# A change to a kernel

A Trainium2 kernel in raw Bass. Each change is traced through the code before it is run; then its result is given, and at the end why.

## The inputs

From the reference program:

~~~python
D_MODEL = 1024
BATCH = 1
SEQ = 512
DEPTH = 2
DEC_BATCH = 8
DEC_SEQ = 1
PAST_LEN = 512
PAGE_SIZE = 128
M_HEADS = 4
M_HEAD_DIM = 128
G_HEADS = 4
G_KEY_DIM = 64
G_VAL_DIM = 128
G_GATE_RANK = 16
G_GATE_TAU = 16.0
A_HEADS = 8
A_QK_DIM = 64
A_V_DIM = 128
CHUNK = 64
Q_BLOCK = 128
FFN_HIDDEN = 2816
CONV_WIDTH = 3
NORM_EPS = 1e-6
N_REC_LAYERS = (DEPTH + 1) // 2
N_ATT_LAYERS = DEPTH // 2
M_W = M_HEADS * M_HEAD_DIM
GK_W = G_HEADS * G_KEY_DIM
GV_W = G_HEADS * G_VAL_DIM
REC_IN_SIZES = (M_W, M_W, M_W, M_W, M_HEADS, M_HEADS, GK_W, GK_W, GV_W, GV_W, G_GATE_RANK)
REC_IN_W = sum(REC_IN_SIZES)
REC_OUT_W = M_W + GV_W
A_QK_W = A_HEADS * 2 * A_QK_DIM
A_V_W = A_HEADS * A_V_DIM
ATT_IN_W = 2 * A_QK_W + A_V_W
kernel_name = 'hybrid_mlstm_gla_diffattn_convffn_step'
~~~

The reference program's inputs, by name, type and shape:

~~~text
x_prompt: float32 [1, 512, 1024]
x_sample: float32 [8, 1, 1024]
state_mlstm_C: float32 [1, 8, 4, 128, 128]
state_mlstm_n: float32 [1, 8, 4, 128]
state_mlstm_m: float32 [1, 8, 4]
state_gla_S: float32 [1, 8, 4, 64, 128]
state_ffn_conv: float32 [2, 8, 2, 2816]
cache_k: float32 [1, 40, 128, 8, 128]
cache_v: float32 [1, 40, 128, 8, 128]
page_table: int32 [8, 4]
norm_mix_g: float32 [2, 1024]
norm_ffn_g: float32 [2, 1024]
rec_w_in: float32 [1, 1024, 3608]
rec_b_mgate: float32 [1, 8]
rec_w_gate_up: float32 [1, 16, 256]
rec_b_gate: float32 [1, 256]
rec_m_norm_g: float32 [1, 128]
rec_g_norm_g: float32 [1, 128]
rec_w_out: float32 [1, 1024, 1024]
att_w_in: float32 [1, 1024, 3072]
att_q_norm_g: float32 [1, 64]
att_k_norm_g: float32 [1, 64]
att_lambda_q1: float32 [1, 64]
att_lambda_k1: float32 [1, 64]
att_lambda_q2: float32 [1, 64]
att_lambda_k2: float32 [1, 64]
att_out_norm_g: float32 [1, 128]
att_w_out: float32 [1, 1024, 1024]
ffn_w_up: float32 [2, 1024, 2816]
ffn_w_gate: float32 [2, 1024, 2816]
ffn_conv_w: float32 [2, 3, 2816]
ffn_conv_b: float32 [2, 2816]
ffn_w_down: float32 [2, 2816, 1024]
~~~

## The kernel

This version passes the check below. Parts that the changes do not touch are left out, as marked.

~~~python
import math
from contextlib import ExitStack
import concourse.bass as bass
import numpy as np
from concourse import mybir
# ... lines 6 to 12 stand in the diff
FFN = 2816
FT = FFN // P
KD = FT // 2
PAGE, PAGES, POOL = 128, 4, 40
# ... lines 17 to 27 left out
S_OUT = 8
S_FFN = 2 * FT
S_DOWN = 16
RAW = 4
PHASES = [("rec_in", S_REC_IN, KT), ("rec_out", S_OUT, KT), ("ffn0", S_FFN, KT), ("down0", S_DOWN, KD),
          ("att_q", A_HEADS, KT), ("att_kv", 2 * A_HEADS, KT), ("att_out", S_OUT, KT), ("ffn1", S_FFN, KT), ("down1", S_DOWN, KD)]
FIRST_SLABS = [28, 0, 4, 8, 12]
HEAD_SLABS = [[13, 1, 5, 9, 24, 25], [14, 2, 6, 10, 26, 27], [15, 3, 7, 11, 16, 17], [18, 19, 20, 21, 22, 23]]
REC_TILES = FIRST_SLABS + sum(HEAD_SLABS, [])
PER_HEAD = len(HEAD_SLABS[0])
# ... lines 38 to 43 left out
PARAMS = [("g_mix0", KT), ("g_ffn0", KT), ("g_mix1", KT), ("g_ffn1", KT),
# ... lines 45 to 53 left out
    at, out = 0, {}
# ... lines 55 to 58 left out
class Steps:
    def __init__(self, sem, names):
        self.sem, self.names = sem, names.split()
        self.n = len(self.names)
    def at(self, name, r=0):
        return r * self.n + self.names.index(name) + 1
    def all(self, r):
        return r * self.n
def build(nc, a):
    F32, F32R, I32 = mybir.dt.float32, mybir.dt.float32r, mybir.dt.int32
    ALU, ACT, AX = mybir.AluOpType, mybir.ActivationFunctionType, mybir.AxisListType
    V, S, G, TE = nc.vector, nc.scalar, nc.gpsimd, nc.tensor
    ds = bass.ds
    ctx = ExitStack()
    with ctx:
        END = 229344
        def place(name, shape, dt=F32, at=None):
            size = 4 * int(np.prod(shape[1:]))
            size += -size % 32
            assert at[0] + size <= END, (name, at[0] + size)
            t = nc.alloc_sbuf_tensor_at(name, shape, dt, offset=at[0])
            at[0] += size
            return t
        def sem(name):
            return ctx.enter_context(nc.semaphore(name))
        hold = [16512]
# ... lines 85 to 88 left out
        one = place("one", [P, 1], at=hold)
        conv_end = place("conv_end", [P, FT, 2 + B], at=hold)
        raw = place("raw", [P, RAW, KD * P], at=hold)
        w_hi = place("w_hi", [P, 2, KD * P], F32R, at=hold)
# ... lines 93 to 101 stand in the diff
        sq = place("sq", [P, 2, NT], at=at)
        rstd = place("rstd", [P, NT], at=at)
        hn = place("hn", [P, 2, NT], at=at)
        at = [region]
        z = place("z", [P, 28, NT], at=at)
        gates = place("gates", [P, NT], at=at)
# ... lines 108 to 118 left out
        at = [work]
# ... lines 120 to 126 left out
        at = [work]
# ... lines 128 to 148 left out
        at = [region]
# ... lines 150 to 154 left out
        at = [region + 12 * NT * 4]
# ... lines 156 to 159 left out
        at = [rows_at]
# ... lines 161 to 163 left out
        at = [work]
        log_a = place("log_a", [P, G_PAIRS, NT], at=at)
# ... lines 166 to 171 left out
        g_g8 = place("g_g8", [P, 1], at=at)
# ... lines 173 to 180 stand in the diff
        pr = place("pr", [P, NT], at=[norm_at])
# ... lines 182 to 189 stand in the diff
        lam = place("lam", [P, 4], at=at)
# ... lines 191 to 193 left out
        ks = place("ks", [P, A_HEADS, B], at=at)
# ... lines 195 to 199 left out
        kraw = place("kraw", [P, NT], at=at)
# ... lines 201 to 210 left out
        vn = place("vn", [P, NT], at=at)
        at_t = place("at_t", [P, 2, T], at=at)
        sq3 = place("sq3", [P, 3, NT], at=at)
        rs3 = place("rs3", [P, 3, NT], at=at)
# ... lines 215 to 221 left out
        at = [pages_at]
# ... lines 223 to 228 left out
        ps = ctx.enter_context(nc.psum_tensor("ps", [P, 8, 512], F32))
        def p_(name, k=0, n=None):
            lo, hi = columns(PARAMS)[0][name]
            return par[:, lo + k:(hi if n is None else lo + k + n)]
        LATE_BANK = (0, 4, 2, 6, 0, 2, 4, 6)
        def c_(name):
            for table, t in ((CONSTS, cst), (CONSTS_REC, crec), (CONSTS_ATT, catt)):
                cols = columns(table)[0]
# ... lines 237 to 253 stand in the diff
        c_s_in, g_s_in = sem("c_s_in"), sem("g_s_in")
# ... lines 255 to 263 left out
        sP, sA = Steps(sem("sum_pe"), "sum"), Steps(sem("sum_act"), "lr rms")
        nA = Steps(sem("norm_act"), "lr rms hi0 hi1 hi2 hi3 hi4 hi5 hi6 hi7")
        nD = Steps(sem("norm_dve"), "n0 n1 lo0 n2 lo1 n3 lo2 n4 lo3 n5 lo4 n6 lo5 n7 lo6 lo7")
# ... lines 267 to 271 left out
        mA = Steps(sem("mlstm_act"), "ws wi e kt vt en abs abs_s sq lr rms")
# ... lines 273 to 278 left out
        lP = Steps(sem("decay_pe"), "up0 up1")
        lA = Steps(sem("decay_act"), "abs0 exp0 ln0 abs1 exp1 ln1")
        lD = Steps(sem("decay_dve"), "z0 lf0 z1 lf1")
        fA = Steps(sem("ffn_act"), "tail gelu hi")
        fD = Steps(sem("ffn_dve"), "u t0 t1 s1 t2 s0 scaled prod lo")
        dA = Steps(sem("gla_decay_act"), "same one near qe aend far kend")
        dD = Steps(sem("gla_decay_dve"), "bc near one qk_near far kend qk_far kd qd")
        gP = Steps(sem("gla_pe"), "nearA nearB far kdt nearC st oi os")
        gA = Steps(sem("gla_act"), "far kdt diag osc")
        gD = Steps(sem("gla_dve"), "n16 n8 n4 n2 n1 n0 s0 s1 s2 s3 kv ss")
# ... lines 289 to 295 left out
        oA = Steps(sem("gla_out_act"), "sq0 sq1 lr0 rms0 lr1 rms1 hi0 hi1")
# ... lines 297 to 300 left out
        aA = Steps(sem("att_act"), "sqq ex0 att0 ex1 sqk kr ex2 att1 ex3 att2 lrq rq vr att3 sqo se lrk rk lro ro vt orow")
# ... lines 302 to 310 left out
        bA = Steps(sem("first_act"), "sqs mask lrs rqs sqq turned kr sqk lrq rq lrk rk vr vt")
# ... lines 312 to 330 left out
        def _(sp):
# ... lines 332 to 406 left out
            load_phase("ffn1", (0, S_FFN // 4))
# ... lines 408 to 414 stand in the diff
                if is_a_wait(4 * i + (f + s - 3)):
                    pe.wait_ge(drained, 4 * i + (f + s - 3))
                for k in range(ks):
# ... lines 418 to 448 stand in the diff
                if groups > 2:
                    with pe.Fori(1, groups) as i:
                        group(i)
                elif groups == 2:
                    group(1)
                if n % 4:
                    group(groups, n % 4)
            def down(name, layer):
# ... lines 457 to 483 stand in the diff
            for n in range(len(FIRST_SLABS)):
                if n == 4:
                    pe.wait_ge(drained, 3)
                    wait(pe, gtD, "a")
# ... lines 488 to 499 stand in the diff
                    for c in range(NC_G):
                        ins = TE.transpose(ps[:, hh, c * P:(c + 1) * P], z[:, 20 + 2 * p + hh, c * P:(c + 1) * P], IDENT)
                ins.then_inc(vP.sem, 1)
            for h in range(M_HEADS):
                q, k, v = z[:, h, :], z[:, 4 + h, :], z[:, 8 + h, :]
                first = len(FIRST_SLABS) + PER_HEAD * h
# ... lines 506 to 547 left out
                TE.matmul(ps[:, 6, 0:B], ONES, nq[:, :], start=True, stop=True).then_inc(mP.sem, 1)
                part(4)
# ... lines 550 to 556 stand in the diff
            decay_up(1)
            pe.wait_ge(drained, S_REC_IN - 1)
            slab_part(S_REC_IN - 1, (S_REC_IN - 1) % 2, range(KT // 2), 2).then_inc(early_free, 1)
            wait(pe, lD, "z0")
# ... lines 561 to 563 left out
            def early(m, bank, step=1):
                n = F_OUT + m // 2
                pe.wait_ge(lo_split, n + 1)
                for t, (w_part, m_part) in enumerate(((w_hi, h_hi), (w_lo, h_hi), (w_hi, h_lo))):
                    if m == 0 and t == 2:
                        wait(pe, hD, "lo")
# ... lines 570 to 577 stand in the diff
                n = F_OUT + S_OUT // 2 + c // 2
                if ks[0] == 0:
                    pe.wait_ge(lo_split, n + 1)
                    if c >= 4:
# ... lines 582 to 600 stand in the diff
                    for n, lv in enumerate(levels):
                        for hh in range(2):
                            r = slice(64 * hh, 64 * hh + 64)
# ... lines 604 to 730 left out
            project("att_q", A_HEADS, done=1, rooted=1)
            pe.wait_ge(catt_in, 16)
# ... lines 733 to 739 stand in the diff
                    ins = TE.transpose(ps[:, 0, c * P:(c + 1) * P], vn[:, c * P:(c + 1) * P], IDENT)
                ins.then_inc(steps.sem, 1)
# ... lines 742 to 764 stand in the diff
                for c in range(2):
                    g = slice(64 * c, 64 * c + 64)
# ... lines 767 to 784 left out
            def page_values(h, steps):
                for j in range(PAGES):
                    pe.wait_ge(v_in[j], 16 * h + 16)
                    for g in range(4):
                        ins = TE.matmul(ps[32 * g:32 * g + 4, 6, 0:2 * P], s_sc[:, j, 4 * g:4 * g + 4],
                                        v_pages[:, j, 2 * P * g:2 * P * (g + 1)], start=j == 0, stop=j == PAGES - 1)
                ins.then_inc(steps.sem, 1)
            def head(h, u, first=False):
# ... lines 793 to 799 stand in the diff
                    if first:
# ... lines 801 to 873 left out
            f_out = FIRST["att_out"]
            def out_terms(s, g, ks, terms):
                for k in ks:
                    w = slice(k * P, (k + 1) * P)
# ... lines 878 to 884 stand in the diff
            score_rows(1, 0, 2, zP)
            wait(pe, aA, "vt", H - 1)
# ... lines 887 to 933 left out
            TE.matmul(ps[:, 7, 2 * P:2 * P + 64], ONES, s_r2[:, 0, :], start=True, stop=True).then_inc(tP.sem, 1)
            wait(pe, eD, "lo2")
            for s in range(2):
                out_terms(s, 0, range(KT - 1, KT), (0, 1, 2))
# ... lines 938 to 944 stand in the diff
            down("down1", 1)
        def walk(eng, name, split, drain):
            nk = dict((n, k) for n, _, k in PHASES)[name]
            total = dict((n, s) for n, s, _ in PHASES)[name]
            loops = (total - 2) // 4
            def step(i, s, left=2):
                if left >= 2:
                    split(name, i, s + 2, nk)
                else:
                    order = [n for n, _, _ in PHASES]
                    after = order.index(name) + 1
                    if after < len(PHASES):
                        split(order[after], 0, 1 - left, PHASES[after][2])
                drain(i, s)
            peeled = {"ffn0": 1, "ffn1": 1, "down0": loops}.get(name, loops if loops == 1 else 0)
            for n in range(4 * peeled):
                step(n // 4, n % 4)
            if loops > peeled:
                with eng.Fori(peeled, loops) as i:
                    for s in range(4):
                        step(i, s)
            for n in range(4 * loops, total):
                step(loops, n - 4 * loops, total - 1 - n)
        @block.scalar
        def _(act):
            LN_EXP = "natural_log_exp_and_others"
            def rsqrt(out, total, n, steps, ln, r=0):
                S.activation(out, total, ACT.Ln, bias=eps[:, :], scale=1.0 / n).then_inc(steps.sem, 1)
                wait(act, steps, ln, r)
                return S.activation(out, out, ACT.Exp, scale=-0.5)
# ... lines 975 to 980 left out
            def square(r, i, c):
                if c >= 2 or not isinstance(i, int) or i:
                    act.wait_ge(summed, 2 * i + (max(KT * r - 1, 0) + c - 1))
                xc = x[:, 2 * i + c, :] if isinstance(i, int) else x[:, ds(2 * i + c, 1), :].rearrange("p o t -> p (o t)")
# ... lines 985 to 994 left out
            def down_squares(name, r, gain):
                def drain(i, s):
                    if s % 2:
                        act.wait_ge(drained, 4 * i + (FIRST[name] + s + 1))
                        high(gain, 2 * i + s // 2)
                        square(r, i, s // 2)
# ... lines 1001 to 1011 stand in the diff
            def normed_high(i, s):
                n = 4 * i + s
                if 1 <= n <= KT // 2:
                    for c in (2 * n - 2, 2 * n - 1):
                        act.wait_ge(n_row, c + 1)
                        S.copy(n_hi[:, c, :], hn[:, c % 2, :]).then_inc(n_high, 1)
            def rec_step(n):
# ... lines 1019 to 1025 stand in the diff
                    split("rec_out", 0, n + 2 - S_REC_IN, KT)
# ... lines 1027 to 1037 left out
                        act.wait_ge(fD.sem, fD.at("s0", r))
                        S.activation(ge[:, :], cc[:, :], ACT.Gelu_apprx_tanh).then_inc(fA.sem, 1)
                    else:
                        act.wait_ge(fD.sem, fD.at("prod", r))
# ... lines 1042 to 1061 left out
            for n in range(2, len(FIRST_SLABS)):
                if n == 4:
                    wait(act, gtP, "acol")
                    S.copy(a_col[:, :, :], ps[:, 5, 0:4 * NC_M].rearrange("p (c h) -> p c h", h=4)).then_inc(gtA.sem, 1)
# ... lines 1066 to 1072 stand in the diff
                wait(act, lA, f"exp{p}")
                S.activation(ln_t[:, p, :], ln_t[:, p, :], ACT.Ln, bias=one[:, :]).then_inc(lA.sem, 1)
            for h in range(M_HEADS):
                first = len(FIRST_SLABS) + PER_HEAD * h
# ... lines 1077 to 1095 left out
                if h < M_HEADS - 1:
                    gate = (z[:, 12:14, :], z[:, 14, :], z[:, 15, :])[h]
# ... lines 1098 to 1107 left out
                if h == M_HEADS - 1:
                    size_of_decay(0)
                    log_of_decay(0)
                    S.copy(lev[:, len(LEVELS) + 1, :], z[:, 16, 0:T]).then_inc(dA.sem, 1)
                wait(act, mD, "hs2", h)
# ... lines 1113 to 1119 stand in the diff
            levels = lev[:, :, :].rearrange("p l t -> p (l t)")
            def same_time(p):
                wait(act, gP, "nearC", p - 1)
                S.copy(lev[:, len(LEVELS) + 1, :], z[:, 16 + p, 0:T]).then_inc(dA.sem, 1)
# ... lines 1124 to 1172 left out
            def sample_squares(p):
                wait(act, gP, "os", p)
                S.copy(g_os[:, :, :], ps[:, 5:7, 384:384 + B]).then_inc(gA.sem, 1)
                for hh in range(2):
                    S.activation(sq[:, hh, T:NT], ps[:, 5 + hh, 384:384 + B], ACT.Square, scale=Q_SCALE).then_inc(oA.sem, 1)
# ... lines 1178 to 1184 stand in the diff
                    S.copy(h_hi[:, 4 + 2 * p + hh, :], hn[:, hh, :]).then_inc(oA.sem, 1)
# ... lines 1186 to 1257 left out
            S.copy(mask_r, c_("causal")).then_inc(bA.sem, 1)
            wait(act, bP, "sqs")
            rsqrt(qs_t[:, :, :].rearrange("p h b -> p (h b)"), ps[:, 6, 0:64], A_QK, bA, "lrs").then_inc(bA.sem, 1)
            S.activation(sq3[:, 0, :], zq[:, 0, :], ACT.Square).then_inc(bA.sem, 1)
# ... lines 1262 to 1276 stand in the diff
            def row_exps(k, bank, steps):
                for c in range(2):
                    ins = S.activation(e_att[:, k % 2, c, 0:(k + 1) * P], ps[:, bank + c, 0:(k + 1) * P], ACT.Exp,
                                       bias=mx[:, k % 2, c:c + 1], scale=-1.0, accum_out=sm[:, k % 2, c:c + 1])
# ... lines 1281 to 1286 left out
            def head(h, u, i, h0):
# ... lines 1288 to 1293 left out
                def copy_t(k):
                    wait(act, aP, f"t{k}", h)
                    row_copy(k, aA)
                S.activation(sq3[:, 0, :], zq_of(h + 1), ACT.Square).then_inc(aA.sem, 1)
                n0 = F_KV + 2 * (h + 1)
                exps(0)
# ... lines 1300 to 1318 stand in the diff
                S.activation(sq3[:, 2, 0:T], ps[:, 5, :], ACT.Square).then_inc(aA.sem, 1)
# ... lines 1320 to 1326 stand in the diff
                S.copy(v_t2[:, 1 - u, :, :].rearrange("p c v -> p (c v)"), ps[:, 0, :]).then_inc(aA.sem, 1)
# ... lines 1328 to 1372 left out
            rsqrt(s_r2[:, 1, :], ps[:, 7, 2 * P:2 * P + 64], P, tA, "lr").then_inc(tA.sem, 1)
# ... lines 1374 to 1389 left out
        def _(dve):
# ... lines 1391 to 1395 left out
            def norm(gain):
                wait(dve, nA, "rms")
                def lo(c):
# ... lines 1399 to 1401 left out
                for c in range(KT):
                    if c >= 2:
                        wait(dve, nD, f"lo{c - 2}")
                    V.scalar_tensor_tensor(out=hn[:, c % 2, :], in0=x[:, c, :], scalar=p_(gain, c, 1), in1=rstd[:, :],
                                           op0=ALU.mult, op1=ALU.mult).then_inc(nD.sem, 1)
                    if c:
                        lo(c - 1)
                lo(KT - 1)
            def nothing(i, s):
                pass
            def low(r, gain, c):
                dve.wait_ge(x_hi, KT * (r - 1) + c + 1)
                V.scalar_tensor_tensor(out=h_lo[:, c, :], in0=x[:, c, :], scalar=p_(gain, c, 1), in1=h_hi[:, c, :].bitcast(F32),
                                       op0=ALU.mult, op1=ALU.subtract).then_inc(x_lo, 1)
            def out_drain(name, r, gain):
                def drain(i, s):
# ... lines 1418 to 1433 stand in the diff
            def q_drain(i, s):
                n = 4 * i + s
# ... lines 1436 to 1442 stand in the diff
                            dve.wait_ge(n_low, c - 1)
                        V.scalar_tensor_tensor(out=hn[:, c % 2, :], in0=x[:, c, :], scalar=p_("g_mix1", c, 1), in1=rstd[:, :],
# ... lines 1445 to 1449 left out
            def ffn(layer):
                name = f"ffn{layer}"
                cw, cb, cs = (columns(PARAMS)[0][f"{n}{layer}"][0] for n in ("conv_w", "conv_b", "conv_s"))
                def drain(i, s):
# ... lines 1454 to 1459 left out
                    if s % 2 == 0:
                        dve.wait_ge(slab_done, 4 * i + (FIRST[name] + s + 1))
                        if not isinstance(i, int) or i:
# ... lines 1463 to 1469 stand in the diff
                        dve.wait_ge(fD.sem, fD.at("t0", r))
                        V.scalar_tensor_tensor(out=cc[:, 0:T], in0=u[:, 1:1 + T], scalar=col(cw, FT), in1=cc[:, 0:T],
                                               op0=ALU.mult, op1=ALU.add).then_inc(fD.sem, 1)
                        V.scalar_tensor_tensor(out=cc[:, T:NT], in0=col(cs, B, B, 2 * B), scalar=col(cw, FT),
                                               in1=cc[:, T:NT], op0=ALU.mult, op1=ALU.add).then_inc(fD.sem, 1)
                        dve.wait_ge(fD.sem, fD.at("s1", r))
                        V.scalar_tensor_tensor(out=cc[:, 0:T], in0=u[:, 0:T], scalar=col(cw), in1=cc[:, 0:T],
                                               op0=ALU.mult, op1=ALU.add).then_inc(fD.sem, 1)
                        V.scalar_tensor_tensor(out=cc[:, T:NT], in0=col(cs, 0, B, 2 * B), scalar=col(cw),
                                               in1=cc[:, T:NT], op0=ALU.mult, op1=ALU.add).then_inc(fD.sem, 1)
                    else:
                        dve.wait_ge(fA.sem, fA.at("gelu", r))
# ... lines 1482 to 1488 stand in the diff
                        lo = a_lo[:, ds(m, 1), :] if not isinstance(m, int) else a_lo[:, m:m + 1, :]
                        hi = a_hi[:, ds(m, 1), :] if not isinstance(m, int) else a_hi[:, m:m + 1, :]
                        V.tensor_tensor(lo, pr[:, :].rearrange("p (o t) -> p o t", o=1), hi.bitcast(F32),
                                        ALU.subtract).then_inc(fD.sem, 1)
# ... lines 1493 to 1537 left out
            def cols_(ap, n):
# ... lines 1539 to 1545 stand in the diff
                V.scalar_tensor_tensor(out=log_a[:, p, :], in0=log_a[:, p, :], scalar=0.0, in1=ln_t[:, p, :], op0=ALU.min,
                                       op1=ALU.subtract).then_inc(lD.sem, 1)
            def running(p):
                wait(dve, lD, f"lf{p}")
# ... lines 1550 to 1552 left out
            for h in range(M_HEADS):
                q, k, v, gate = z[:, h, :], z[:, 4 + h, :], z[:, 8 + h, :], z[:, 12 + h, :]
# ... lines 1555 to 1673 left out
            def early_drain(m, bank, step=1):
                if m % 2:
                    dve.wait_ge(slab_done, F_OUT + m // 2 + 1)
# ... lines 1677 to 1687 stand in the diff
                marks = c_("near").rearrange("p (n t) -> p n t", t=WIDE)
# ... lines 1689 to 1781 left out
            def late_drain(c):
                if c % 2:
                    dve.wait_ge(slab_done, F_OUT + S_OUT // 2 + c // 2 + 1)
                else:
# ... lines 1786 to 1792 stand in the diff
                late_drain(2 * s)
# ... lines 1794 to 2044 left out
            wait(dve, tA, "hi")
            V.tensor_tensor(n_lo[:, :, T:NT], s_o2[:, :].rearrange("p (b h) -> p h b", b=B), n_hi[:, :, T:NT].bitcast(F32),
# ... lines 2047 to 2053 stand in the diff
                return G.tensor_tensor(out, a_, row.unsqueeze(2).to_broadcast([P, B, n]), ALU.mult)
# ... lines 2055 to 2227 left out
    last = np.zeros((w.shape[0], P), w.dtype)
# ... lines 2229 to 2233 left out
    before = (i[:, None] <= i[None, :])
    lo = i < 64
# ... lines 2236 to 2269 left out
           "b_gate": feature_tiles(v["rec_b_gate"][0]), "g_m": v["rec_m_norm_g"][0][:, None],
# ... lines 2271 to 2280 left out
        up, gate = slabs(v["ffn_w_up"][layer]), slabs(v["ffn_w_gate"][layer])
# ... lines 2282 to 2319 left out
    s1 = o["o_conv_s1"].transpose(0, 3, 2, 1).reshape(2, B, FFN)
# ... lines 2321 to 2329 left out
~~~

## The check

Each version is built for the chip and then run in the instruction-level simulator with its race detector on. The run must end, and the outputs must be finite and agree with the reference within bounds. A version can fail by a data race, a semaphore race, a deadlock, NaN or inf, wrong values, a read of memory that it has not written, or a refusal by the build. The simulator fills memory that was never written with NaN and refuses most reads of bytes that still belong to an earlier tile.

## Change 1, to the kernel above

~~~diff
--- before.py
+++ after.py
@@ -6,7 +6,8 @@
 P = 128
 D_MODEL, T, B = 1024, 512, 8
 NT = T + B
-HALF = NT // 2
+HALF = 256
+SPLIT = ((0, HALF), (HALF, NT))
 KT = D_MODEL // P
 M_HEADS, G_PAIRS, A_HEADS, A_QK = 4, 2, 8, 64
 G_KEY = 64
@@ -93,9 +94,9 @@
         w_lo = place("w_lo", [P, 2, KD * P], F32R, at=hold)
         pages_at = hold[0]
         k_pages = place("k_pages", [P, PAGES, D_MODEL], at=[pages_at])
-        h_hi = place("h_hi", [P, KT, NT], F32R, at=hold)
-        v_pages = place("v_pages", [P, PAGES, D_MODEL], at=[hold[0]])
-        h_lo = place("h_lo", [P, KT, NT], F32R, at=hold)
+        v_pages = place("v_pages", [P, PAGES, D_MODEL], at=[pages_at + 4 * KT * NT])
+        h_both = place("h_both", [P, 2, KT, NT], F32R, at=hold)
+        h_lo, h_hi = h_both[:, 0, :, :], h_both[:, 1, :, :]
         region = hold[0]
         norm_at = END - 5 * 4 * NT
         at = [norm_at]
@@ -173,8 +174,8 @@
         assert at[0] <= norm_at, (at[0], norm_at)
         ln_t = g_h
         at = [region]
-        a_hi = place("a_hi", [P, FT, NT], F32R, at=at)
-        a_lo = place("a_lo", [P, FT, NT], F32R, at=at)
+        a_both = place("a_both", [P, 2, FT, NT], F32R, at=at)
+        a_lo, a_hi = a_both[:, 0, :, :], a_both[:, 1, :, :]
         ub = place("ub", [P, 2, 2 + NT], at=at)
         cc = place("cc", [P, NT], at=at)
         ge = place("ge", [P, NT], at=at)
@@ -182,8 +183,8 @@
         ssum = ge[:, :]
         assert at[0] <= norm_at, (at[0], norm_at)
         at = [region]
-        n_hi = place("n_hi", [P, KT, NT], F32R, at=at)
-        n_lo = place("n_lo", [P, KT, NT], F32R, at=at)
+        n_both = place("n_both", [P, 2, KT, NT], F32R, at=at)
+        n_lo, n_hi = n_both[:, 0, :, :], n_both[:, 1, :, :]
         zq = place("zq", [P, A_HEADS, NT], at=at)
         catt = place("catt", [P, columns(CONSTS_ATT)[1]], at=at)
         ptab = place("ptab", [1, B * PAGES], I32, at=at)
@@ -237,17 +238,33 @@
                 if name in cols:
                     return t[:, cols[name][0]:cols[name][1]]
         def half(bank, h):
-            return ps[:, bank + h, 0:HALF]
+            return ps[:, bank + h, 512 - HALF:512] if h == 0 else ps[:, bank + h, 0:NT - HALF]
         def pair(bank):
-            return ps[:, bank:bank + 2, 0:HALF]
-        def two(ap):
-            return ap.rearrange("p (a t) -> p a t", a=2)
+            return ps[:, bank:bank + 2, :].rearrange("p a t -> p (a t)")[:, 512 - HALF:512 - HALF + NT]
+        def part_of(g):
+            return slice(*SPLIT[g])
+        def low_sum(bank):
+            return ps[:, bank, 0:HALF]
+        def weight_tile(bank, w_h, w_l, both, k, start, stop):
+            lo, hi = 0, 1
+            for g in range(2):
+                for n, (w_part, m) in enumerate(((w_h, hi), (w_h, lo), (w_l, hi))):
+                    ins = TE.matmul(half(bank, g), w_part, both[:, m, k, part_of(g)], start=start and n == 0, stop=stop and n == 2)
+            return ins
+        def wide_tile(bank, w_h, w_l, both, k, start, stop):
+            lo, hi = 0, 1
+            TE.matmul(ps[:, bank, :].rearrange("p (m t) -> p m t", m=2), w_h, both[:, :, k, 0:HALF], start=start, stop=False)
+            TE.matmul(half(bank, 0), w_l, both[:, hi, k, 0:HALF], start=False, stop=stop)
+            for n, (w_part, m) in enumerate(((w_h, hi), (w_h, lo), (w_l, hi))):
+                ins = TE.matmul(half(bank, 1), w_part, both[:, m, k, HALF:NT], start=start and n == 0, stop=stop and n == 2)
+            return ins
         IDENT, ONES = c_("ident"), c_("ones")
         F_OUT = FIRST["rec_out"]
         landed = [sem(f"landed{i}") for i in range(RAW)]
         hi_split, lo_split = sem("hi_split"), sem("lo_split")
         slab_done = sem("slab_done")
         drained = sem("drained")
+        low_down = sem("low_down")
         x_in, par_in = [sem("x_in0"), sem("x_in1")], sem("par_in")
         crec_in, catt_in, ptab_in = sem("crec_in"), sem("catt_in"), sem("ptab_in")
         outs = sem("outs")
@@ -408,7 +425,7 @@
             load_phase("down1", (0, S_DOWN // 4))
         @block.tensor
         def _(pe):
-            def multiply(name, hi, lo, i, s, bank, k_at, ks, first, last, ready=None, w_at=0, signal=True, free=None):
+            def multiply(name, both, i, s, bank, k_at, ks, first, last, ready=None, w_at=0, signal=True, free=None, tile=weight_tile):
                 f = FIRST[name]
                 buf = (f + s) % 2
                 pe.wait_ge(lo_split, 4 * i + (f + s + 1))
@@ -418,31 +435,26 @@
                     if ready is not None:
                         pe.wait_ge(*ready(w_at + k))
                     w = slice((w_at + k) * P, (w_at + k + 1) * P)
-                    for h in range(2):
-                        for w_part, m_part in ((w_hi, hi), (w_hi, lo), (w_lo, hi)):
-                            start = first and k == 0 and w_part is w_hi and m_part is hi
-                            stop = last and k == ks - 1 and w_part is w_lo
-                            ins = TE.matmul(half(bank, h), w_part[:, buf, w],
-                                            m_part[:, k_at + k, h * HALF:(h + 1) * HALF], start=start, stop=stop)
+                    ins = tile(bank, w_hi[:, buf, w], w_lo[:, buf, w], both, k_at + k, first and k == 0, last and k == ks - 1)
                     if free is not None and k < ks - 1:
                         ins.then_inc(free, 1)
                 if signal:
                     ins.then_inc(slab_done, 1)
             def first_slab(name, r, bank):
                 ready = lambda k: (x_lo, KT * (r - 1) + k + 1)
-                multiply(name, h_hi, h_lo, 0, 0, 0, 0, KT - 1, True, False, ready, signal=False)
+                multiply(name, h_both, 0, 0, 0, 0, KT - 1, True, False, ready, signal=False)
                 pe.wait_ge(summed, KT * r + KT - 1)
                 for g in range(2):
-                    ins = TE.matmul(half(bank, g), ONES, ssum[:, g * HALF:(g + 1) * HALF], start=True, stop=True)
+                    ins = TE.matmul(half(bank, g), ONES, ssum[:, part_of(g)], start=True, stop=True)
                 ins.then_inc(sP.sem, 1)
-                multiply(name, h_hi, h_lo, 0, 0, 0, KT - 1, 1, False, True, ready, w_at=KT - 1)
-            def project(name, n, done=0, hi=h_hi, lo=h_lo, last_tiles=None, rooted=None):
+                multiply(name, h_both, 0, 0, 0, KT - 1, 1, False, True, ready, w_at=KT - 1)
+            def project(name, n, done=0, both=h_both, last_tiles=None, rooted=None):
                 def group(i, slabs=4):
                     for s in range(slabs):
                         if not (isinstance(i, int) and 4 * i + s < done):
                             if rooted is not None and isinstance(i, int) and 4 * i + s == done + 1:
                                 wait(pe, sA, "rms", rooted)
-                            multiply(name, hi, lo, i, s, 2 * s, 0, KT, True, True,
+                            multiply(name, both, i, s, 2 * s, 0, KT, True, True,
                                      free=last_tiles if isinstance(i, int) and 4 * i + s == n - 1 else None)
                 groups = n // 4
                 group(0)
@@ -457,27 +469,23 @@
                 with pe.Fori(0, S_DOWN // 4) as i:
                     for s in range(4):
                         wait(pe, fD, "lo", layer * FT + (KD * (s % 2 + 1) - 1))
-                        multiply(name, a_hi, a_lo, i, s, 4 * (s // 2), KD * (s % 2), KD, s % 2 == 0, s % 2 == 1)
-            def slab_part(n, buf, ks, bank, hi=h_hi, lo=h_lo):
+                        multiply(name, a_both, i, s, 4 * (s // 2), KD * (s % 2), KD, s % 2 == 0, s % 2 == 1, tile=wide_tile)
+            def slab_part(n, buf, ks, bank, both=h_both):
                 if ks[0] == 0:
                     pe.wait_ge(lo_split, n + 1)
                 for k in ks:
                     w = slice(k * P, (k + 1) * P)
-                    for g in range(2):
-                        for w_part, m_part in ((w_hi, hi), (w_hi, lo), (w_lo, hi)):
-                            ins = TE.matmul(half(bank, g), w_part[:, buf, w], m_part[:, k, g * HALF:(g + 1) * HALF],
-                                            start=k == 0 and w_part is w_hi and m_part is hi,
-                                            stop=k == KT - 1 and w_part is w_lo)
+                    ins = weight_tile(bank, w_hi[:, buf, w], w_lo[:, buf, w], both, k, k == 0, k == KT - 1)
                 if KT - 1 in ks:
                     ins.then_inc(slab_done, 1)
                 return ins
             def norm(bank):
                 pe.wait_ge(summed, KT - 1)
                 for h in range(2):
-                    TE.matmul(half(bank, h), ONES, ssum[:, h * HALF:(h + 1) * HALF], start=True, stop=False)
+                    TE.matmul(half(bank, h), ONES, ssum[:, part_of(h)], start=True, stop=False)
                 pe.wait_ge(squared, KT)
                 for h in range(2):
-                    ins = TE.matmul(half(bank, h), ONES, sq[:, (KT - 1) % 2, h * HALF:(h + 1) * HALF], start=False, stop=True)
+                    ins = TE.matmul(half(bank, h), ONES, sq[:, (KT - 1) % 2, part_of(h)], start=False, stop=True)
                 ins.then_inc(nP.sem, 1)
             pe.wait_ge(par_in, 32)
             norm(6)
@@ -488,12 +496,12 @@
                     for c in range(NC_M):
                         ins = TE.transpose(ps[:, 5, 4 * c:4 * c + 4], a_row[0:4, c * P:(c + 1) * P], IDENT[0:4, 0:4])
                     ins.then_inc(gtP.sem, 1)
-                multiply("rec_in", h_hi, h_lo, 0, n, 2 * (n % 4), 0, KT, True, True,
+                multiply("rec_in", h_both, 0, n, 2 * (n % 4), 0, KT, True, True,
                          (lambda k: (nD.sem, nD.at(f"lo{k}"))) if n == 0 else None)
             def decay_up(p):
                 for n in range(2):
                     ins = TE.matmul(half(6 * p, n), c_("w_gate_up")[64:80, p * P:(p + 1) * P],
-                                    gates[64:80, n * HALF:(n + 1) * HALF], start=True, stop=True)
+                                    gates[64:80, part_of(n)], start=True, stop=True)
                 ins.then_inc(lP.sem, 1)
             def v_chunks(p):
                 for hh in range(2):
@@ -550,7 +558,7 @@
                 wait(pe, mA, "sq", h)
                 wait(pe, mD, "kv", h)
                 for n in range(2):
-                    ins = TE.matmul(half(4, n), ONES, sq[:, 0, n * HALF:(n + 1) * HALF], start=True, stop=True)
+                    ins = TE.matmul(half(4, n), ONES, sq[:, 0, part_of(n)], start=True, stop=True)
                 ins.then_inc(mP.sem, 1)
                 if h < M_HEADS - 1:
                     part(5)
@@ -570,8 +578,8 @@
                     for k in range(KT // 2):
                         w = slice((m % 2 * 4 + k) * P, (m % 2 * 4 + k + 1) * P)
                         for g in range(2):
-                            ins = TE.matmul(ps[:, bank + step * g, 0:HALF], w_part[:, n % 2, w],
-                                            m_part[:, k, g * HALF:(g + 1) * HALF], start=t == 0 and k == 0,
+                            ins = TE.matmul(half(bank + (step - 1) * g, g), w_part[:, n % 2, w],
+                                            m_part[:, k, part_of(g)], start=t == 0 and k == 0,
                                             stop=t == 2 and k == KT // 2 - 1)
                 ins.then_inc(slab_done if m % 2 else early_done, 1)
             def late(c, ks):
@@ -582,19 +590,14 @@
                         pe.wait_ge(drained, F_OUT + (1, 3, 3, 4)[c - 4])
                 for k in ks:
                     w = slice((c % 2 * 4 + k) * P, (c % 2 * 4 + k + 1) * P)
-                    for g in range(2):
-                        for w_part, m_part in ((w_hi, h_hi), (w_hi, h_lo), (w_lo, h_hi)):
-                            ins = TE.matmul(half(LATE_BANK[c], g), w_part[:, n % 2, w],
-                                            m_part[:, 4 + k, g * HALF:(g + 1) * HALF],
-                                            start=k == 0 and w_part is w_hi and m_part is h_hi,
-                                            stop=k == KT // 2 - 1 and w_part is w_lo)
+                    ins = weight_tile(LATE_BANK[c], w_hi[:, n % 2, w], w_lo[:, n % 2, w], h_both, 4 + k, k == 0, k == KT // 2 - 1)
                     if c == S_OUT - 1 and k < KT // 2 - 1:
                         ins.then_inc(tile_free, 1)
                 if KT // 2 - 1 in ks:
                     ins.then_inc(slab_done if c % 2 else late_done, 1)
             def sums_of(bank, hh):
                 for n in range(2):
-                    ins = TE.matmul(half(bank, n), ONES, sq[:, hh, n * HALF:(n + 1) * HALF], start=True, stop=True)
+                    ins = TE.matmul(half(bank, n), ONES, sq[:, hh, part_of(n)], start=True, stop=True)
                 ins.then_inc(oP.sem, 1)
             def near_levels(p, levels, at_bank):
                 for c in range(NC_G):
@@ -733,7 +736,7 @@
             HALVES = c_("ones_half")
             def sums(bank, n, steps):
                 for g in range(2):
-                    ins = TE.matmul(half(bank, g), HALVES, sq3[:, n, g * HALF:(g + 1) * HALF], start=True, stop=True)
+                    ins = TE.matmul(half(bank, g), HALVES, sq3[:, n, part_of(g)], start=True, stop=True)
                 ins.then_inc(steps.sem, 1)
             def v_rows(steps):
                 for c in range(4):
@@ -742,23 +745,23 @@
             slab = FIRST["att_kv"]
             pe.wait_ge(drained, FIRST["att_q"] + 5)
             pe.wait_ge(n_low, KT)
-            slab_part(slab, slab % 2, range(KT // 2), 0, n_hi, n_lo)
+            slab_part(slab, slab % 2, range(KT // 2), 0, n_both)
             pe.wait_ge(drained, slab)
             wait(pe, lamD, "prod")
             TE.matmul(ps[:, 5, 0:2], ONES[0:64, :], lam[0:64, 0:2], start=True, stop=True).then_inc(lamP.sem, 1)
             wait(pe, bA, "sqs")
             TE.matmul(ps[:, 6, 0:64], HALVES, qs_r[:, :, :].rearrange("p h b -> p (h b)"), start=True,
                       stop=True).then_inc(bP.sem, 1)
-            slab_part(slab, slab % 2, range(KT // 2, KT), 0, n_hi, n_lo)
+            slab_part(slab, slab % 2, range(KT // 2, KT), 0, n_both)
             wait(pe, bD, "qs")
             wait(pe, lamA, "exp")
             TE.transpose(ps[0:64, 5, 0:P], qs[:, :, :].rearrange("p h b -> p (h b)"), IDENT).then_inc(bP.sem, 1)
             wait(pe, bA, "sqq")
             sums(2, 0, bP)
-            slab_part(slab + 1, (slab + 1) % 2, range(KT // 2), 6, n_hi, n_lo)
+            slab_part(slab + 1, (slab + 1) % 2, range(KT // 2), 6, n_both)
             wait(pe, bA, "sqk")
             sums(4, 1, bP)
-            slab_part(slab + 1, (slab + 1) % 2, range(KT // 2, KT), 6, n_hi, n_lo)
+            slab_part(slab + 1, (slab + 1) % 2, range(KT // 2, KT), 6, n_both)
             wait(pe, bA, "vr")
             v_rows(bP)
             def score_rows(u, i, bank, steps):
@@ -793,7 +796,7 @@
                 n = FIRST["att_kv"] + 2 * (h + 1)
                 bufs = (FIRST["att_kv"] % 2, (FIRST["att_kv"] + 1) % 2)
                 def part(s, k0, k1):
-                    slab_part(n + s, bufs[s], range(k0, k1), 0, n_hi, n_lo)
+                    slab_part(n + s, bufs[s], range(k0, k1), 0, n_both)
                 def scores(i):
                     score_rows(u, i, 2, aP)
                 def turn(i):
@@ -878,7 +881,7 @@
                     for t in terms:
                         w_part, m_part = ((w_hi, n_hi), (w_lo, n_hi), (w_hi, n_lo))[t]
                         ins = TE.matmul(half(2 * s, g), w_part[:, (f_out + s) % 2, w],
-                                        m_part[:, k, g * HALF:(g + 1) * HALF],
+                                        m_part[:, k, part_of(g)],
                                         start=k == 0 and t == 0, stop=k == KT - 1 and t == 2)
                 return ins
             wait(pe, aD, "kn", H - 1)
@@ -938,7 +941,7 @@
             wait(pe, tD, "lo")
             for s in range(2):
                 out_terms(s, 1, range(KT), (0, 1, 2)).then_inc(slab_done, 1)
-            project("att_out", S_OUT, done=2, hi=n_hi, lo=n_lo)
+            project("att_out", S_OUT, done=2, both=n_both)
             pe.wait_ge(drained, FIRST["ffn1"] - 1)
             first_slab("ffn1", 3, 4)
             project("ffn1", S_FFN, done=1, rooted=2)
@@ -1001,11 +1004,11 @@
                 return drain
             def root(r, bank):
                 wait(act, sP, "sum", r - 1)
-                rsqrt(two(rstd[:, :]), pair(bank), D_MODEL, sA, "lr", r - 1).then_inc(sA.sem, 1)
+                rsqrt(rstd[:, :], pair(bank), D_MODEL, sA, "lr", r - 1).then_inc(sA.sem, 1)
             def norm(bank):
                 wait(act, nP, "sum")
                 wait(act, small, "eps")
-                rsqrt(two(rstd[:, :]), pair(bank), D_MODEL, nA, "lr").then_inc(nA.sem, 1)
+                rsqrt(rstd[:, :], pair(bank), D_MODEL, nA, "lr").then_inc(nA.sem, 1)
                 for c in range(KT):
                     wait(act, nD, f"n{c}")
                     S.copy(h_hi[:, c, :], hn[:, c % 2, :]).then_inc(nA.sem, 1)
@@ -1019,7 +1022,7 @@
                 act.wait_ge(slab_done, n + 1)
                 out = gates[:, :] if REC_TILES[n] == 28 else z[:, REC_TILES[n], :]
                 bank = 2 * (n % 4) if n < len(FIRST_SLABS) else 2
-                S.copy(two(out), pair(bank)).then_inc(drained, 1)
+                S.copy(out, pair(bank)).then_inc(drained, 1)
                 if n + 2 < S_REC_IN:
                     split("rec_in", 0, n + 2, KT)
                 else:
@@ -1066,7 +1069,7 @@
                 rec_step(n)
             def size_of_decay(p):
                 wait(act, lP, f"up{p}")
-                S.activation(two(ln_t[:, p, :]), pair(6 * p), ACT.Abs, bias=p_("b_gate", p, 1)).then_inc(lA.sem, 1)
+                S.activation(ln_t[:, p, :], pair(6 * p), ACT.Abs, bias=p_("b_gate", p, 1)).then_inc(lA.sem, 1)
             def log_of_decay(p):
                 wait(act, lA, f"abs{p}")
                 S.activation(ln_t[:, p, :], ln_t[:, p, :], ACT.Exp, scale=-1.0).then_inc(lA.sem, 1)
@@ -1113,7 +1116,7 @@
                 S.activation(sq[:, 0, :], h_head[:, :], ACT.Square).then_inc(mA.sem, 1)
                 rec_step(first + 4)
                 wait(act, mP, "ssq", h)
-                rsqrt(two(rstd[:, :]), pair(4), P, mA, "lr", h).then_inc(mA.sem, 1)
+                rsqrt(rstd[:, :], pair(4), P, mA, "lr", h).then_inc(mA.sem, 1)
                 if h < M_HEADS - 1:
                     rec_step(first + 5)
             TAU = 1.0 / 16.0
@@ -1178,7 +1181,7 @@
             def roots(p):
                 for hh, bank in ((0, 3), (1, 5)):
                     wait(act, oP, f"ssq{hh}", p)
-                    rsqrt(two(sq[:, hh, :]), pair(bank), P, oA, f"lr{hh}", p).then_inc(oA.sem, 1)
+                    rsqrt(sq[:, hh, :], pair(bank), P, oA, f"lr{hh}", p).then_inc(oA.sem, 1)
             def output_highs(p):
                 for hh in range(2):
                     wait(act, oD, f"mix{hh}", p)
@@ -1262,15 +1265,15 @@
             wait(act, bP, "turn")
             S.copy(q_turned, ps[0:64, 5, 0:P]).then_inc(bA.sem, 1)
             act.wait_ge(slab_done, F_KV + 1)
-            S.copy(two(kraw[:, :]), pair(0)).then_inc(bA.sem, 1)
-            S.activation(two(sq3[:, 1, :]), pair(0), ACT.Square).then_inc(bA.sem, 1)
+            S.copy(kraw[:, :], pair(0)).then_inc(bA.sem, 1)
+            S.activation(sq3[:, 1, :], pair(0), ACT.Square).then_inc(bA.sem, 1)
             wait(act, bP, "ssq")
-            rsqrt(two(rs3[:, 0, :]), pair(2), A_QK, bA, "lrq").then_inc(bA.sem, 1)
+            rsqrt(rs3[:, 0, :], pair(2), A_QK, bA, "lrq").then_inc(bA.sem, 1)
             split("att_kv", 0, 2, KT)
             wait(act, bP, "ssk")
-            rsqrt(two(rs3[:, 1, :]), pair(4), A_QK, bA, "lrk").then_inc(bA.sem, 1)
+            rsqrt(rs3[:, 1, :], pair(4), A_QK, bA, "lrk").then_inc(bA.sem, 1)
             act.wait_ge(slab_done, F_KV + 2)
-            S.copy(two(vn[:, :]), pair(6)).then_inc(bA.sem, 1)
+            S.copy(vn[:, :], pair(6)).then_inc(bA.sem, 1)
             wait(act, bP, "vtr")
             S.copy(v_t2[:, 0, :, :].rearrange("p c v -> p (c v)"), ps[:, 0, :]).then_inc(bA.sem, 1)
             split("att_kv", 0, 3, KT)
@@ -1300,19 +1303,19 @@
                 copy_t(0)
                 exps(1)
                 act.wait_ge(slab_done, n0 + 1)
-                S.activation(two(sq3[:, 1, :]), pair(0), ACT.Square).then_inc(aA.sem, 1)
-                S.copy(two(kraw[:, :]), pair(0)).then_inc(aA.sem, 1)
+                S.activation(sq3[:, 1, :], pair(0), ACT.Square).then_inc(aA.sem, 1)
+                S.copy(kraw[:, :], pair(0)).then_inc(aA.sem, 1)
                 exps(2)
                 copy_t(1)
                 exps(3)
                 copy_t(2)
                 split("att_kv", i, 2 * (h0 + 2), KT)
                 wait(act, aP, "ssq", h)
-                rsqrt(two(rs3[:, 0, :]), pair(6), A_QK, aA, "lrq", h).then_inc(aA.sem, 1)
+                rsqrt(rs3[:, 0, :], pair(6), A_QK, aA, "lrq", h).then_inc(aA.sem, 1)
                 act.wait_ge(slab_done, n0 + 2)
                 act.wait_ge(vn_out, 16 * (h + 1))
                 wait(act, aG, "vs", h)
-                S.copy(two(vn[:, :]), pair(0)).then_inc(aA.sem, 1)
+                S.copy(vn[:, :], pair(0)).then_inc(aA.sem, 1)
                 copy_t(3)
                 split("att_kv", i, 2 * (h0 + 2) + 1, KT)
                 wait(act, aP, "v3", h)
@@ -1320,7 +1323,7 @@
                 wait(act, aD, "sub", h)
                 page_exps(aA)
                 wait(act, aP, "ssk", h)
-                rsqrt(two(rs3[:, 1, :]), pair(2), A_QK, aA, "lrk", h).then_inc(aA.sem, 1)
+                rsqrt(rs3[:, 1, :], pair(2), A_QK, aA, "lrk", h).then_inc(aA.sem, 1)
                 wait(act, aP, "sso", h)
                 rsqrt(rs3[:, 2, 0:T], ps[:, 4, :], P, aA, "lro", h).then_inc(aA.sem, 1)
                 wait(act, aP, "vtr", h)
@@ -1418,16 +1421,18 @@
                     c = 4 * i + s
                     dve.wait_ge(slab_done, 4 * i + (FIRST[name] + s + 1))
                     xc = x[:, c, :]
-                    V.tensor_tensor(two(xc), two(xc), pair(2 * (s % 4)), ALU.add).then_inc(drained, 1)
+                    V.tensor_tensor(xc, xc, pair(2 * (s % 4)), ALU.add).then_inc(drained, 1)
                     low(r, gain, c)
                 return drain
-            def down_drain(name, r=0, gain=None):
+            def down_drain(name, r=0, gain=None, before=0):
                 def drain(i, s):
                     if s % 2:
                         dve.wait_ge(slab_done, 4 * i + (FIRST[name] + s + 1))
                         xc = x[:, 2 * i + s // 2, :] if isinstance(i, int) else \
                             x[:, ds(2 * i + s // 2, 1), :].rearrange("p o t -> p (o t)")
-                        V.tensor_tensor(two(xc), two(xc), pair(4 * (s // 2)), ALU.add).then_inc(drained, 2)
+                        V.tensor_tensor(xc[:, 0:HALF], xc[:, 0:HALF], low_sum(4 * (s // 2)), ALU.add).then_inc(low_down, 1)
+                        dve.wait_ge(low_down, 2 * i + (s // 2 + 1 + before))
+                        V.tensor_tensor(xc, xc, pair(4 * (s // 2)), ALU.add).then_inc(drained, 2)
                         if gain is not None:
                             low(r, gain, 2 * i + s // 2)
                 return drain
@@ -1436,7 +1441,7 @@
                 dve.wait_ge(slab_done, FIRST["att_q"] + n + 1)
                 if n == 0:
                     wait(dve, sA, "rms", 1)
-                V.tensor_tensor(two(zq[:, n, :]), pair(2 * s), two(rstd[:, :]), ALU.mult).then_inc(drained, 1)
+                V.tensor_tensor(zq[:, n, :], pair(2 * s), rstd[:, :], ALU.mult).then_inc(drained, 1)
                 if 1 <= n <= KT // 2:
                     for c in (2 * n - 2, 2 * n - 1):
                         if c >= 2:
@@ -1463,7 +1468,7 @@
                             dve.wait_ge(fA.sem, fA.at("tail", r - 2))
                         elif s == 0:
                             wait(dve, sA, "rms", 2 * layer)
-                        V.tensor_tensor(two(u[:, 2:2 + NT]), pair(2 * (s % 4)), two(rstd[:, :]), ALU.mult).then_inc(fD.sem, 1)
+                        V.tensor_tensor(u[:, 2:2 + NT], pair(2 * (s % 4)), rstd[:, :], ALU.mult).then_inc(fD.sem, 1)
                         dve.wait_ge(fD.sem, fD.at("u", r))
                         V.tensor_scalar(cc[:, :], u[:, 2:2 + NT], col(cw, 2 * FT), col(cb), ALU.mult,
                                         ALU.add).then_inc(fD.sem, 1)
@@ -1482,7 +1487,7 @@
                         V.tensor_tensor(ge[:, :], ge[:, :], rstd[:, :], ALU.mult).then_inc(fD.sem, 1)
                         dve.wait_ge(fD.sem, fD.at("scaled", r))
                         dve.wait_ge(slab_done, 4 * i + (FIRST[name] + s + 1))
-                        V.tensor_tensor(two(pr[:, :]), two(ge[:, :]), pair(2 * (s % 4)), ALU.mult).then_inc(fD.sem, 1)
+                        V.tensor_tensor(pr[:, :], ge[:, :], pair(2 * (s % 4)), ALU.mult).then_inc(fD.sem, 1)
                         dve.wait_ge(fD.sem, fD.at("prod", r))
                         dve.sem_inc(drained, 2)
                         dve.wait_ge(fA.sem, fA.at("hi", r))
@@ -1539,7 +1544,7 @@
                 return ap.unsqueeze(1).to_broadcast([P, n, ap.shape[1]])
             def decay_input(p):
                 wait(dve, lA, f"abs{p}")
-                V.tensor_scalar(two(log_a[:, p, :]), pair(6 * p), p_("b_gate", p, 1), None, ALU.add).then_inc(lD.sem, 1)
+                V.tensor_scalar(log_a[:, p, :], pair(6 * p), p_("b_gate", p, 1), None, ALU.add).then_inc(lD.sem, 1)
             def decay_log(p):
                 wait(dve, lA, f"ln{p}")
                 wait(dve, lD, f"z{p}")
@@ -1677,11 +1682,11 @@
                 else:
                     dve.wait_ge(early_done, m // 2 + 1)
                 if step == 1:
-                    ins = V.tensor_tensor(two(x[:, m, :]), two(x[:, m, :]), pair(bank), ALU.add)
+                    ins = V.tensor_tensor(x[:, m, :], x[:, m, :], pair(bank), ALU.add)
                 else:
                     for g in range(2):
-                        t = slice(g * HALF, (g + 1) * HALF)
-                        ins = V.tensor_tensor(x[:, m, t], x[:, m, t], ps[:, bank + step * g, 0:HALF], ALU.add)
+                        t = part_of(g)
+                        ins = V.tensor_tensor(x[:, m, t], x[:, m, t], half(bank + (step - 1) * g, g), ALU.add)
                 ins.then_inc(rD.sem, 1)
             def near(p):
                 out = g_near[:, :, :, :].rearrange("p h c t -> p (h c) t")
@@ -1786,7 +1791,7 @@
                     dve.wait_ge(late_done, c // 2 + 1)
                 wait(dve, rD, f"m{c}")
                 xc = x[:, c, :]
-                V.tensor_tensor(two(xc), two(xc), pair(LATE_BANK[c]), ALU.add).then_inc(drained, 1)
+                V.tensor_tensor(xc, xc, pair(LATE_BANK[c]), ALU.add).then_inc(drained, 1)
                 if c < KT // 2:
                     low(1, "g_ffn0", c)
             for s in range(S_OUT // 2 - 1):
@@ -2047,7 +2052,7 @@
                             ALU.subtract).then_inc(tD.sem, 1)
             walk(dve, "att_out", split, out_drain("att_out", 3, "g_ffn1"))
             ffn(1)
-            walk(dve, "down1", split, down_drain("down1"))
+            walk(dve, "down1", split, down_drain("down1", before=KT))
         @block.gpsimd
         def _(pool):
             def times_rows(out, a_, row, n):
~~~

### Trace

1. Hunks, in order.
 - Constants: `HALF` 260 to 256, and `SPLIT` is ((0,256),(256,520)).
 - SBUF: `h_both`, `a_both` and `n_both` hold lo first, hi second. `v_pages` gets an explicit address.
 - Helpers: `half`, `pair`, `low_sum`, `weight_tile`, `wide_tile`; `two` is removed; semaphore `low_down` is new.
 - PE: `multiply`, `project`, `slab_part`, `down`, `norm`, `early`, `late`, and the sums use the new halves. Only `down` passes `wide_tile`.
 - ACT: copies and roots read `pair` flat into flat outputs.
 - DVE: drains read flat. `down_drain` gains a low addition, an increment and a wait. `down1` passes `before=KT`.

2. Geometry. For even bank b, `half(b,0)` is bank b columns 256:512, 256 wide. `half(b,1)` is bank b+1 columns 0:264. `pair(b)` flattens 1024 columns and takes 256:776, which is 520. Column 256 is token 0, column 512 is token 256, column 775 is token 519. That matches `part_of`. Every matmul stays in one bank and under 512 columns.

3. Rank changes. `S.copy(out, pair(bank))` has [128,520] on both sides. `u[:, 2:2+NT]`, `zq[:, n, :]`, `ln_t[:, p, :]` and `sq3[:, 1, :]` are also 520 wide. Each DVE instruction still has one PSUM tensor input, within the Trainium skill's PSUM limit for VectorE.

4. `weight_tile`: are start flags right? For k=0, g=0, n=0 starts bank b; g=1, n=0 starts bank b+1. For k=1..7 all starts are false, and n=2 at the last k stops. The six products are hi·hi, hi·lo and lo·hi in each half, as before. The two halves lie in different banks, so neither start clears the other's written bits.

5. `wide_tile`, k=0 of slab s=0. The first matmul moves `both[:, :, k, 0:HALF]`, shape [128,2,256], into one 512-column bank. With m=0 as lo, columns 0:256 receive w_h·lo and 256:512 receive w_h·hi. `start=True` applies here alone. The next matmul adds w_l·hi at 256:512, whose bits are already set. Bank b+1 gets all three products for tokens 256:520. At k=5 everything accumulates. Slab s=1 has `first=False`, so it continues the sums, with `k_at` 11; its k=10 is the last. The low columns take 22 products, all unsaved until the drain.

6. No matmul into the low columns itself carries a stop flag. Could that leave them incomplete? The PSUM page of the Trainium skill says the last flag has no observable effect on hardware, and that hardware permits a synchronised read of a partial sum. `slab_done` is attached to the last matmul of bank b+1. Matmuls complete in program order, so all low products precede that increment.

7. Is the low half added exactly once? For s=1, i=0, DVE adds `low_sum(0)` to x tokens 0:256 and increments `low_down` to 1, waits for 2·0+0+1+0=1, then adds `pair(0)`. For s=3 the bank is 4 and the wait is 2. At i=3, s=3 the wait is 2·3+2=8. With 16 slabs there are eight drains, so `down0` ends at 8, equal to `KT`. `down1` starts by waiting for 9 after its own increment and ends at 16. The wait is inside the drain and works with a symbolic i. A single engine increments and waits, so no other increment can meet the wait.

8. Can PE overwrite the low columns early? `drained` rises by 2 only with the second addition, and the first was waited for already. PE waits on `drained` in `multiply` when `is_a_wait` holds. Both reads precede that signal. ACT's `high` also waits on `drained`, hence sees final x. While DVE reads banks 0 and 1, the next tile goes to banks 4 and 5.

9. Early and late banks. For `step` s, g=1 gives `half(bank+s-1, 1)`, which is bank+s columns 0:264; g=0 is bank columns 256:512. `early_drain` uses the same expression. With step 1 it reduces to `pair(bank)`. The sites agree.

10. Could the move from 0:260 to 256:512 strike other live columns? Visible case: `ps[:, 5:7, 384:392]` holds GLA samples, and `sums_of(5, ...)` now writes bank 5 at 256:512. `sample_squares` copies those samples and squares them into `sq[:, hh, T:NT]`; the sums read that same `sq`, so they depend on the squares. The copy to `g_os` is issued earlier on ACT, a strict FIFO queue. The lines with the PE wait are left out. Both forms use bank 5, so the bank ordering need is unchanged.

11. More shared banks. `ps[:, 6, 0:64]` was inside the old slab and is now outside the bank 6 range. Page values at bank 6, 0:256 likewise. `ps[:, 7, 256:320]` overlapped columns 256:260 before and 256:264 now, so its ordering need already existed. `ps[:, 5, 0:2]` and the turned queries at bank 5, 0:128 meet `half(4,1)` as before. Several mLSTM and GLA outputs are in left-out lines; they cannot be tested here.

12. SBUF sizes. One h part is 8·520·4 = 16640 bytes, `h_both` 33280; the two old buffers sum to the same, both multiples of 32. `v_pages` starts at `pages_at` + 4·8·520 = +16640, the old address. `a_both` is 91520 bytes, and `n_both` 33280. No region grows.

13. Swapped order under aliases: `k_pages` now lies over h_lo and `v_pages` over h_hi. For ffn1, h_hi follows attention-output drains, whose `slab_done` follows PE's page-value matmuls. h_lo waits for `x_hi`, later still, and page scores precede page values through `s_sc`. Their loads' waits are left out. In attention all matmuls use `n_both`. `a_hi` now lies where `a_lo` was; the hi write comes just before the matching lo write. Remaining transfers out of that region are in left-out lines.

14. Views. `h_hi`, `a_hi` and `n_hi` are now slices of a tensor; static, dynamic and `bitcast` uses need only an AP. `a_hi[:, ds(m, 1), :]` keeps its dimension, and the hi slice adds a fixed offset. `two` has no printed use left.

15. Weighing. No printed line gives a fault. The riskiest new access is the read of `low_sum` at columns 0:256, closed by `ins.then_inc(slab_done, 1)` after all matmuls of the tile and by `drained` after the second addition. The residual risk is live data in columns 260:512 in left-out phases, or hidden waits tied to the swapped buffers. The forecast is that the version passes.

Verdict before the run: it passes the check (chance of passing: 77 in 100).

### Result

The version passed the check. It also gave the right result on a Trainium2 chip.

## Why change 1 passed

A near version was refused by the build:

~~~text
AssertionError: tensor_tensor: in0 and in1 cannot both be in PSUM; an instruction reads at most one non-scalar input from PSUM (copy one to SBUF first)
  line 964, in walk: step(n // 4, n % 4)
  line 961, in step: drain(i, s)
  line 1478, in drain: add_low(2 * (s % 4)).then_inc(fD.sem, 1)
  line 1416, in add_low: return V.tensor_tensor(half(bank, 0), half(bank, 0), low_sum(bank), ALU.add)
~~~

From that version to this one (the hunks that bear on the fault; 4 others are left out):

~~~diff
--- before.py
+++ after.py
@@ -254,5 +254,5 @@
         def wide_tile(bank, w_h, w_l, both, k, start, stop):
             lo, hi = 0, 1
-            TE.matmul(ps[:, bank, :].rearrange("p (m t) -> p m t", m=2), w_h, both[:, :, k, 0:HALF], start=start, stop=stop)
+            TE.matmul(ps[:, bank, :].rearrange("p (m t) -> p m t", m=2), w_h, both[:, :, k, 0:HALF], start=start, stop=False)
             TE.matmul(half(bank, 0), w_l, both[:, hi, k, 0:HALF], start=False, stop=stop)
             for n, (w_part, m) in enumerate(((w_h, hi), (w_h, lo), (w_l, hi))):
@@ -426,5 +426,5 @@
         @block.tensor
         def _(pe):
-            def multiply(name, both, i, s, bank, k_at, ks, first, last, ready=None, w_at=0, signal=True, free=None, tile=wide_tile):
+            def multiply(name, both, i, s, bank, k_at, ks, first, last, ready=None, w_at=0, signal=True, free=None, tile=weight_tile):
                 f = FIRST[name]
                 buf = (f + s) % 2
@@ -470,5 +470,5 @@
                     for s in range(4):
                         wait(pe, fD, "lo", layer * FT + (KD * (s % 2 + 1) - 1))
-                        multiply(name, a_both, i, s, 4 * (s // 2), KD * (s % 2), KD, s % 2 == 0, s % 2 == 1)
+                        multiply(name, a_both, i, s, 4 * (s // 2), KD * (s % 2), KD, s % 2 == 0, s % 2 == 1, tile=wide_tile)
             def slab_part(n, buf, ks, bank, both=h_both):
                 if ks[0] == 0:
@@ -1413,6 +1413,4 @@
             def nothing(i, s):
                 pass
-            def add_low(bank):
-                return V.tensor_tensor(half(bank, 0), half(bank, 0), low_sum(bank), ALU.add)
             def low(r, gain, c):
                 dve.wait_ge(x_hi, KT * (r - 1) + c + 1)
@@ -1447,6 +1442,4 @@
                 if n == 0:
                     wait(dve, sA, "rms", 1)
-                add_low(2 * s).then_inc(low_q, 1)
-                dve.wait_ge(low_q, n + 1)
                 V.tensor_tensor(zq[:, n, :], pair(2 * s), rstd[:, :], ALU.mult).then_inc(drained, 1)
                 if 1 <= n <= KT // 2:
@@ -1476,6 +1469,4 @@
                         elif s == 0:
                             wait(dve, sA, "rms", 2 * layer)
-                        add_low(2 * (s % 4)).then_inc(fD.sem, 1)
-                        dve.wait_ge(fD.sem, fD.at("up", r))
                         V.tensor_tensor(u[:, 2:2 + NT], pair(2 * (s % 4)), rstd[:, :], ALU.mult).then_inc(fD.sem, 1)
                         dve.wait_ge(fD.sem, fD.at("u", r))
@@ -1495,7 +1486,6 @@
                         dve.wait_ge(fA.sem, fA.at("gelu", r))
                         V.tensor_tensor(ge[:, :], ge[:, :], rstd[:, :], ALU.mult).then_inc(fD.sem, 1)
+                        dve.wait_ge(fD.sem, fD.at("scaled", r))
                         dve.wait_ge(slab_done, 4 * i + (FIRST[name] + s + 1))
-                        add_low(2 * (s % 4)).then_inc(fD.sem, 1)
-                        dve.wait_ge(fD.sem, fD.at("gate", r))
                         V.tensor_tensor(pr[:, :], ge[:, :], pair(2 * (s % 4)), ALU.mult).then_inc(fD.sem, 1)
                         dve.wait_ge(fD.sem, fD.at("prod", r))
~~~

The riskiest place is the low product in `down`. `wide_tile` puts w_h·lo in columns 0:256 of the bank and the other products of tokens 0:256 in 256:512, so a drain must add both.

`down_drain` does this in SBUF. `V.tensor_tensor(xc[:, 0:HALF], xc[:, 0:HALF], low_sum(4 * (s // 2)), ALU.add)` has one PSUM input, `low_sum`. The second addition reads x back only after `dve.wait_ge(low_down, 2 * i + (s // 2 + 1 + before))`, which gives 1 to 8 in `down0` and 9 to 16 in `down1`. The VectorE page says the DRAIN after each op does not make a same-engine read after write safe, and names a semaphore among the cures.

The near version made `wide_tile` the default of `multiply` and folded the low part with `V.tensor_tensor(half(bank, 0), half(bank, 0), low_sum(bank), ALU.add)`, both inputs in PSUM. The message names that call from the `ffn` drain. `q_drain` called `add_low` too (not run). The rule is in the message; the PSUM page agrees that VectorE takes at most one PSUM tensor input and adds that the chip reads a second as zeros.

Here `multiply` defaults to `weight_tile`, which leaves no separate low sum, and only `down` passes `wide_tile`. The change of the wide matmul to `stop=False` was not tested alone.

The trace in hindsight. The forecast was right. Steps 3, 5 and 7 decided it: one PSUM input per VectorE instruction, the low products in their own 256 columns, and one low addition per drain with waits 1 to 8 and 9 to 16. Those counts, the 22 low products and the byte totals 16640, 33280 and 91520 recount correctly.

Two sentences of the trace are false, without effect on the forecast. Step 2 says that every matmul is under 512 columns, but the first matmul of `wide_tile` moves [128,2,256], exactly 512 columns, which still fits one bank. Step 13 says that in attention all matmuls use `n_both`, but `project("att_q", A_HEADS, done=1, rooted=1)` takes the default `both=h_both`, so the page loads over `h_both` must also come after those reads. In step 5, "`start=True` applies here alone" holds for bank b only, since the first matmul into bank b+1 starts too.

Steps 10, 11 and 13 rested partly on left-out lines: the PE wait before the sums, mLSTM and GLA outputs in banks now written at 256:512, and the page loads over `h_both`. The simulator pass shows no race or wrong value there in that run, and the chip gave the right result. Neither run shows which unseen wait gives the order.

To carry over. When a matmul is widened so that partial products land in separate PSUM columns, check that each consumer adds them exactly once, that the VectorE addition takes only one tensor input from PSUM, and that a wait or an explicit drain stands before the next VectorE instruction reads its result.
